# A change to a kernel

A Trainium2 kernel in Tile. Each change is traced through the code before it is run; then its result is given, and at the end why.

## The inputs

From the reference program:

~~~python
D_MODEL = 1024
BATCH = 1
SEQ = 1024
DEPTH = 1
MIX_WIDTH = D_MODEL
GLA_WIDTH = MIX_WIDTH // 2
CONV_WIDTH = MIX_WIDTH - GLA_WIDTH
GLA_HEADS = 4
GLA_DV = GLA_WIDTH // GLA_HEADS
GLA_DK = GLA_DV // 2
GLA_KEY_WIDTH = GLA_HEADS * GLA_DK
GATE_RANK = 16
GATE_TAU = 16.0
CHUNK = 64
CONV_GROUPS = 8
CONV_K = 3
D_FF = 2816
EPS = 1e-6
SPLIT_SIZES = (GLA_KEY_WIDTH,
               GLA_KEY_WIDTH,
               GLA_WIDTH,
               GLA_WIDTH,
               GATE_RANK,
               CONV_WIDTH,
               CONV_WIDTH,
               CONV_WIDTH)
SPLIT_POINTS = tuple(int(v) for v in np.cumsum(SPLIT_SIZES)[:-1])
PROJ_WIDTH = int(sum(SPLIT_SIZES))
kernel_name = "hymba_style_gla_shortconv_macaron"
_drawn_inputs = setup_inputs
def setup_inputs(seed: int = 0) -> dict:
    key = jax.random.key(seed)
    ks = jax.random.split(key, 20)
    f32 = jnp.float32
    def nrm(k, shape, fan_in):
        return jax.random.normal(k, shape, f32) * (fan_in ** -0.5)
    def gain(k, shape):
        return 1.0 + 0.02 * jax.random.normal(k, shape, f32)
    return {
        "x": jax.random.normal(ks[0], (BATCH, SEQ, D_MODEL), f32),
        "ffn1_norm": gain(ks[1], (DEPTH, D_MODEL)),
        "ffn1_w_gate": nrm(ks[2], (DEPTH, D_MODEL, D_FF), D_MODEL),
        "ffn1_w_up": nrm(ks[3], (DEPTH, D_MODEL, D_FF), D_MODEL),
        "ffn1_w_down": nrm(ks[4], (DEPTH, D_FF, D_MODEL), D_FF),
        "mix_norm": gain(ks[5], (DEPTH, D_MODEL)),
        "w_in": nrm(ks[6], (DEPTH, D_MODEL, PROJ_WIDTH), D_MODEL),
        "w_a2": nrm(ks[7], (DEPTH, GATE_RANK, GLA_KEY_WIDTH), GATE_RANK),
        "b_a": 0.01 * jax.random.normal(ks[8], (DEPTH, GLA_KEY_WIDTH), f32),
        "gla_out_norm": gain(ks[9], (DEPTH, GLA_DV)),
        "conv_w": nrm(ks[10], (DEPTH, CONV_K, CONV_WIDTH), CONV_K),
        "w_out": nrm(ks[11], (DEPTH, MIX_WIDTH, D_MODEL), MIX_WIDTH),
        "ffn2_norm": gain(ks[12], (DEPTH, D_MODEL)),
        "ffn2_w_gate": nrm(ks[13], (DEPTH, D_MODEL, D_FF), D_MODEL),
        "ffn2_w_up": nrm(ks[14], (DEPTH, D_MODEL, D_FF), D_MODEL),
        "ffn2_w_down": nrm(ks[15], (DEPTH, D_FF, D_MODEL), D_FF),
        "final_norm": gain(ks[16], (D_MODEL,)),
    }
def setup_inputs(seed=0):
    import zlib
    import numpy as np
    out = dict(_drawn_inputs(seed))
    spreads = {}
    factors = {'ffn1_norm': 4.558,
     'b_a': 23.446,
     'gla_out_norm': 34.388,
     'ffn2_norm': 8.0,
     'final_norm': 8.177}
    for name, (base, spread) in spreads.items():
        noise = np.random.default_rng([zlib.crc32(name.encode()), seed]).standard_normal(out[name].shape)
        drawn = base * np.exp(spread * noise) if base else spread * noise
        out[name] = __import__('jax').numpy.asarray(drawn.astype(out[name].dtype))
    for name, factor in factors.items():
        out[name] = (out[name] * factor).astype(out[name].dtype)
    return out
~~~

## The kernel

This version passes the check below. Parts that the changes do not touch are left out, as marked.

~~~python
from collections import deque
from contextlib import ExitStack
import numpy as np
import concourse.bass as bass
import concourse.tile as tile
from concourse import mybir
from concourse._compat import with_exitstack
F32 = mybir.dt.float32
F32R = mybir.dt.float32r
I32 = mybir.dt.int32
AF = mybir.ActivationFunctionType
ALU = mybir.AluOpType
P = 128
D = 1024
T = 1024
KT = D // P
HALF = 512
DFF = 2816
NF = DFF // P
H = 4
DK = 64
LEVELS = (64, 32, 16, 8, 4, 2, 1)
EPS = 1e-6
TAU = 16.0
GRP = {"q": 0, "k": 1, "g": 2, "u": 4, "b": 6, "c": 8}
OPS = {1: ("L11", "R11"), 2: ("L12", "R21"), 3: ("L22", "S4"), 4: ("T4", "R22"),
       5: ("T1", "S1"), 6: ("T2", "S2"), 7: ("T3", "S3")}
UPS = (1, 5, 6, 2, 7, 3, 4)
DOWN = (1, 2, 6, 3, 7, 5, 4)
PASSES = ((0, 0), (0, 1), (1, 0))
@with_exitstack
def trunk(ctx: ExitStack, tc: tile.TileContext, a, out):
    nc = tc.nc
    ctx.enter_context(nc.allow_non_contiguous_dma(reason="small layouts"))
    cp = ctx.enter_context(tc.tile_pool(name="cp", bufs=1))
    wp = ctx.enter_context(tc.tile_pool(name="wp", bufs=1))
    xp = ctx.enter_context(tc.tile_pool(name="xp", bufs=1, side="right"))
    rp = ctx.enter_context(tc.tile_pool(name="rp", bufs=1, side="right"))
    hp = ctx.enter_context(tc.tile_pool(name="hp", bufs=4))
    uid = [0]
    def nm(s):
        uid[0] += 1
        return f"{s}_{uid[0]}"
    BUFS = {"wo": 5, "wr": 4, "wt": 2, "ao": 3, "t2": 14}
    WIDE = {"wo": 1024, "wr": 1024, "ao": 1024, "t2": 512}
    def room(tag, name, dt=F32):
        return (wp if tag in ("wo", "ao") else rp).tile([P, WIDE[tag]], dt, tag=tag, bufs=BUFS[tag], name=nm(name))
    def t2(name):
        return room("t2", name)
    V, G, S = nc.vector, nc.gpsimd, nc.scalar
    def sub(eng, o, x, y):
        eng.tensor_tensor(o, x, y, op=ALU.subtract)
    def add(eng, o, x, y):
        eng.tensor_tensor(o, x, y, op=ALU.add)
    def split(src, hi, lo, eng=None):
        S.copy(hi, src)
        sub(eng or V, lo, src, hi.bitcast(F32))
    def operand(tag, name, src, eng=None):
        t = room(tag, name, F32R)
        split(src, t[:, 0:512], t[:, 512:1024], eng)
        return t
    used = {"wo": 0, "wr": 0, "wt": 0}
    todo, ready = deque(), {}
    def room_for(tag):
        def take():
            if used[tag] >= BUFS[tag]:
                return False
            used[tag] += 1
            return True
        return take
    def always():
        return True
    def pump(n=None):
        while todo and n != 0:
            n = n and n - 1
            tag, step = todo[0]
            if not tag():
                return
            todo.popleft()
            step()
    def free(tag, n=1):
        used[tag] -= n
        assert used[tag] >= 0
    def need(key):
        if key not in ready:
            pump()
        return ready[key]
    def plan(key, src, order):
        st = {}
        where = {"L11": (0, 0), "T1": (0, 0), "L21": (0, 1), "T3": (0, 1), "L22": (1, 0), "L12": (1, 1)}
        left = {0: {"T1", "T3"}, 1: {"L22", "L12"}, "t": {"T4"}}
        def at(name):
            if name in ("T2", "T4"):
                return st["t"]
            i, c = where[name]
            return st[i][:, c * 512:(c + 1) * 512]
        def part(name):
            def go():
                ready[key, name] = operand("wo", "w", at(name))
                for i, s in left.items():
                    if name in s:
                        s.remove(name)
                        if not s:
                            free("wt" if i == "t" else "wr")
            todo.append((room_for("wo"), go))
        def sums(i):
            def go():
                if i == 2:
                    st["t"] = t2("T")
                x, y = {1: ("L21", "L11"), 2: ("L22", "T1"), 3: ("L22", "L21"), 4: ("L12", "T2")}[i]
                sub(V if i in (2, 4) else G, at(f"T{i}"), at(x), at(y))
            todo.append((room_for("wt") if i == 2 else always, go))
        load(st, src)
        part("L11")
        for i in (1, 2, 3):
            sums(i)
        for p in order[1:]:
            part(OPS[p][0])
            if p == 6:
                sums(4)
    def load(st, src):
        def go(i):
            st[i] = room("wr", "raw")
            nc.sync.dma_start(out=st[i], in_=src[i])
        for i in range(2):
            todo.append((room_for("wr"), lambda i=i: go(i)))
    def plan_plain(key, src, order, home=None, when=None):
        st = {}
        def part(n, name, i, c):
            def go():
                x = st[i][:, c * 512:(c + 1) * 512]
                if home:
                    if n == 0:
                        st["home"] = home()
                    t = st["home"][:, n, :]
                    split(x, t[:, 0:512], t[:, 512:1024])
                    ready[key, name] = t
                else:
                    ready[key, name] = operand("wo", "w", x)
                if name in ("L22", "L12" if order[1] == "L21" else "L21"):
                    free("wr")
            todo.append((when or room_for("wo"), go))
        load(st, src)
        where = {"L11": (0, 0), "L12": (1, 1), "L21": (0, 1), "L22": (1, 0)}
        for n, name in enumerate(order):
            part(n, name, *where[name])
    def plan_unit(src):
        st = {}
        key = ("u", units[0])
        units[0] += 1
        def load():
            st[0] = room("wr", "raw")
            nc.sync.dma_start(out=st[0], in_=src)
        def high():
            st[1] = room("wo", "whi", F32R)
            S.copy(st[1], st[0])
        def low():
            lo = room("wo", "wlo", F32R)
            sub(V, lo, st[0], st[1].bitcast(F32))
            free("wr")
            ready[key] = (st[1], lo)
        todo.extend([(room_for("wr"), load), (room_for("wo"), high), (room_for("wo"), low)])
    units, taken = [0], [0]
    def take():
        u = need(("u", taken[0]))
        taken[0] += 1
        return u
    def retire():
        free("wo", 2)
    clock, later = [0.0], []
    def spawn(gen, wait=0.0):
        later.append([clock[0] + wait, gen])
    def tick(us):
        pump()
        clock[0] += us
        for e in list(later):
            if e[0] <= clock[0]:
                w = next(e[1], None)
                if w is None:
                    later.remove(e)
                else:
                    e[0] = clock[0] + w
    def finish():
        while later:
            tick(100.0)
    nhalf = cp.tile([P, 4], F32, name="nhalf")
    V.memset(nhalf, -0.5)
    warm = cp.tile([P, 1], F32, name="warm")
    S.activation(warm, nhalf[:, 0:1], AF.Silu)
    ones = cp.tile([P, P], F32, name="ones")
    V.memset(ones, 1.0)
    ident = cp.tile([P, P], F32, name="ident")
    gains = cp.tile([P, 4, KT], F32, name="gains")
    w_a1 = cp.tile([P, KT, 16], F32, name="w_a1")
    xs = [xp.tile([P, T], F32, tag=f"x{k}", name=f"x{k}") for k in range(KT)]
    def xh(k, n):
        return xs[k][:, n * HALF:(n + 1) * HALF]
    tiny = ctx.enter_context(tc.tile_pool(name="tiny", bufs=2))
    ctx.enter_context(tc.tile_pool(name="pad", bufs=1)).tile([P, 16], F32, name="pad")
    def rstd_of(ss, n):
        ms = tiny.tile([P, 4], F32, tag="ms", name=nm("ms"))
        G.tensor_scalar_add(ms[:, :n], ss[:, :n], EPS)
        r = tiny.tile([P, 4], F32, tag="rs", name=nm("rs"))
        G.tensor_tensor(r[:, :n], ms[:, :n], nhalf[:, :n], op=ALU.pow)
        return r
    class Norm:
        def __init__(self, c, w=HALF, chain=None):
            self.c, self.w, self.n, self.chain, self.sums = c, w, w // P, chain, []
        def x(self, k):
            return xs[k][:, self.c:self.c + self.w]
        def square(self, k):
            q = t2("sq")[:, :self.w]
            S.activation(q, self.x(k), AF.Square, scale=D ** -0.5)
            return q
        def add(self, k):
            q, sums = self.square(k), self.sums
            if k < 1 + (self.chain is None):
                sums.append(q)
            elif self.chain:
                add(self.chain, sums[0], sums[0], q)
            else:
                i = k % 2 if k < 6 else 0
                add((V, G)[i], sums[i], sums[i], q)
                if k == 6:
                    add(V, sums[0], sums[0], sums.pop())
        def stat(self, st, q, start, stop):
            for j in range(self.n):
                nc.tensor.matmul(st[j], q[:, j * P:(j + 1) * P], ones[:, 0:2], start=start, stop=stop)
        def fin(self, bank, keep=True, waits=(2.7, 1.3), fill=lambda: None):
            n = self.n
            st = bank("st")
            self.stat([st[:, 2 * j:2 * j + 2] for j in range(n)], self.sums[0], True, True)
            ss = tiny.tile([P, 8], F32, tag="st", name=nm("ss"))
            fill()
            V.tensor_scalar_add(ss[:, 0:2 * n], st[:, 0:2 * n], EPS)
            r = tiny.tile([P, 4], F32, tag="rs", name=nm("rs"))
            G.tensor_tensor(r[:, :n], ss.rearrange("p (j c) -> p j c", c=2)[:, :n, 0], nhalf[:, :n], op=ALU.pow)
            fill()
            yield waits[0]
            dg = t2("dg")[:, :self.w]
            V.tensor_tensor(dg.rearrange("p (j c) -> p j c", j=n), ident.unsqueeze(1).to_broadcast([P, n, P]),
                            r[:, :n].unsqueeze(2).to_broadcast([P, n, P]), op=ALU.mult)
            yield waits[1]
            rp = bank("rb")[:, :self.w]
            nc.tensor.matmul(rp, ones, dg, start=True, stop=True)
            self.r = rp
            if keep:
                self.r = t2("rb")[:, :self.w]
                S.copy(self.r, rp)
            fill()
        def raw(self, o, g, k):
            V.scalar_tensor_tensor(o, self.x(k), gains[:, g, k:k + 1], self.r, op0=ALU.mult, op1=ALU.mult)
    def product(ps, lt, r, start):
        n, last = 0, 3 * len(r) - 1
        for k, rk in enumerate(r):
            for i, j in PASSES:
                c = 512 * i + k * P
                nc.tensor.matmul(ps, lt[:, c:c + P], rk[j], start=(start and n == 0), stop=(n == last),
                                 skip_group_check=True)
                n += 1
    def part_of(lt, j):
        return lt[:, j * P:(j + 1) * P], lt[:, 512 + j * P:512 + (j + 1) * P]
    class Ffn:
        def __init__(self, i, g):
            self.i, self.g = i, g
            self.raws, self.h, self.acts, self.pool, self.start = {}, {}, {}, None, None
        def weights(self):
            w, wd = a[f"ffn{self.i}_w"], a[f"ffn{self.i}_wd"]
            by_k = ("L11", "L21", "L12", "L22")
            plan_plain((self.i, "f", 0), w[0], by_k)
            plan_plain((self.i, "f", 1), w[1], by_k, lambda: self.place("S3", [P, 4, 1024]), lambda: self.pool is not None)
            for f in range(2, NF):
                plan((self.i, "f", f), w[f], UPS)
                if f % 2 == 0:
                    plan((self.i, "d", f // 2 - 1), wd[f // 2 - 1], DOWN)
            plan_plain((self.i, "d", NF // 2 - 1), wd[NF // 2 - 1], ("L11", "L12", "L21", "L22"))
        def left(self, item, p):
            return need(((self.i,) + item, OPS[p][0]))
        def bank(self, i):
            return self.pp.tile([P, 512], F32, tag=f"B{i}", name=nm("ps"))
        def bank_norm(self, s):
            return self.bank({"st": 7, "rb": 6}[s])
        def place(self, s, shape=[P, 2, 4, HALF]):
            if s in ("S2", "S3", "S4"):
                return self.pool.tile(shape, F32R, tag=s, name=nm(s))
            return hp.tile(shape, F32R, tag="h", name=nm(s))
        def right(self, name, s):
            self.h[name] = self.place(s)
        def part(self, s, k, src):
            split(src, self.h[s][:, 0, k, :], self.h[s][:, 1, k, :])
        def half0(self, norm):
            raws, prev = self.raws, None
            for i in range(9):
                q, k = divmod(i, 4)
                if i < 8:
                    if k == 0:
                        self.right(("R11", "R21")[q], "R")
                    if q == 0:
                        if k < 3:
                            t = room("ao", "hraw")
                            raws[0, k], raws[1, k] = t[:, 0:512], t[:, 512:1024]
                        else:
                            raws[0, k], raws[1, k] = t2("hraw"), t2("hraw")
                    norm.raw(raws[q, k], self.g, i)
                if prev:
                    self.part(*prev)
                    yield 1.3
                prev = ("R11", "R21")[q % 2], k, raws.get((q, k))
        def half1(self, norm):
            raws = self.raws
            self.right("R12", "S4")
            self.right("R22", "R")
            r = {}
            for q in range(2):
                for k in range(4):
                    r[q, k] = t2("hraw")
                    norm.raw(r[q, k], self.g, 4 * q + k)
                    self.part(("R12", "R22")[q], k, r[q, k])
                yield 3.0
            self.right("S1", "R")
            self.right("S2", "S2")
            for k in range(4):
                add(V, r[1, k], r[0, k], r[1, k])
                self.part("S1", k, r[1, k])
                sub(V, r[1, k], r[1, k], raws[0, k])
                self.part("S2", k, r[1, k])
                sub(G, raws[0, k], raws[0, k], r[0, k])
                sub(G, raws[1, k], raws[1, k], r[1, k])
                yield 3.0
        def half1_end(self):
            for q in range(2):
                self.right(("S3", "S4")[q], ("S3", "S4")[q])
                for k in range(4):
                    self.part(("S3", "S4")[q], k, self.raws[q, k])
                    if k % 2:
                        yield 2.7
            self.raws.clear()
        def r_of(self, s):
            t = self.h[s]
            return [(t[:, 0, k, :], t[:, 1, k, :]) for k in range(4)]
        def plain(self):
            for n in range(2):
                for f in range(2):
                    pss = [self.bank(4 * n + 2 * f + m) for m in range(2)]
                    for q in range(2):
                        lts = [need(((self.i, "f", f), f"L{m + 1}{q + 1}")) for m in range(2)]
                        for k, rk in enumerate(self.r_of(f"R{q + 1}{n + 1}")):
                            for m in range(2):
                                for t, (i, j) in enumerate(PASSES):
                                    c = 512 * i + k * P
                                    nc.tensor.matmul(pss[m], lts[m][:, c:c + P], rk[j],
                                                     start=(q == 0 and k == 0 and t == 0),
                                                     stop=(q == 1 and k == 3 and t == 2))
                            if k < 3:
                                tick(1.36)
                        if q:
                            sg = t2("sg")
                            S.activation(sg, pss[0], AF.Silu)
                            V.tensor_tensor(sg, sg, pss[1], op=ALU.mult)
                            self.acts[f] = self.acts.get(f, ()) + (sg,)
                        if n and f == 0:
                            free("wo", 2)
                        tick(1.36)
        def ups(self, f, pre=None):
            b = 4 * (f % 2)
            st = {"a": b, "b": b + 1, "c": b + 2, "e": b + 3}
            def bk(s):
                st[s] = self.bank(st[s])
                return st[s]
            for p in UPS:
                lt, r = self.left(("f", f), p), self.r_of(OPS[p][1])
                if p == 1:
                    product(bk("a"), lt, r, True)
                    S.copy(bk("b"), st["a"])
                elif p == 5:
                    product(bk("e"), lt, r, True)
                    p5 = t2("p5")
                    S.copy(p5, st["e"])
                elif p == 6:
                    product(st["b"], lt, r, False)
                    S.copy(bk("c"), st["b"])
                elif p == 2:
                    product(st["a"], lt, r, False)
                    u0 = t2("act")
                    S.activation(u0, st["a"], AF.Silu)
                elif p == 7:
                    product(st["c"], lt, r, False)
                    u1 = t2("act")
                    add(V, u1, st["c"], p5)
                elif p == 3:
                    product(st["b"], lt, r, False)
                    add(V, st["b"], st["b"], p5)
                    V.tensor_tensor(u0, u0, st["b"], op=ALU.mult)
                else:
                    product(st["c"], lt, r, False)
                    g1 = t2("sg")
                    S.activation(g1, st["c"], AF.Silu)
                    V.tensor_tensor(u1, u1, g1, op=ALU.mult)
                free("wo")
                tick(2.72)
                if pre and p in (6, 7):
                    next(pre, None)
            self.acts[f] = (u0, u1)
        def xadd(self, d, n, ps):
            V.scalar_tensor_tensor(xh(d, n), ps, 0.5, xh(d, n), op0=ALU.mult, op1=ALU.add)
        def pre(self, g):
            (r11, r12), (r21, r22) = self.acts.pop(2 * g), self.acts.pop(2 * g + 1)
            s1, s2 = t2("S1"), t2("S2")
            def op(x):
                return lambda: operand("ao", "act", x)
            self.rights = rs = []
            rs += [op(r11)(), op(r21)()]
            yield
            add(V, s1, r12, r22)
            sub(V, s2, s1, r11)
            sub(G, r21, r21, s2)
            sub(G, r12, r11, r12)
            rs += [op(s2)(), op(r21), op(r12), op(s1), op(r22)]
            yield
        def down(self, g):
            a0, b0 = [0, 3, 1, 2], [4, 7, 5, 6]
            av, bv = {}, {}
            for n, p in enumerate(DOWN):
                lt, rt = self.left(("d", g), p), self.rights[n]
                r = [(rt[:, 0:512], rt[:, 512:1024])]
                for j in range(4):
                    l4 = part_of(lt, j)
                    if p == 1:
                        av[j] = self.bank(a0[j])
                        self.prod1(av[j], l4, r, True)
                        bv[j] = self.bank(b0[j])
                        S.copy(bv[j], av[j])
                    elif p == 2:
                        self.prod1(av[j], l4, r, False)
                        self.xadd(j, 0, av[j])
                    elif p == 6:
                        self.prod1(bv[j], l4, r, False)
                        av[j] = self.bank(a0[j])
                        S.copy(av[j], bv[j])
                    elif p == 3:
                        self.prod1(bv[j], l4, r, False)
                        self.xadd(4 + j, 0, bv[j])
                    elif p == 7:
                        self.prod1(av[j], l4, r, False)
                        self.xadd(4 + j, 1, av[j])
                    elif p == 5:
                        bv[j] = self.bank(b0[j])
                        self.prod1(bv[j], l4, r, True)
                        t = t2("dx")
                        S.mul(t, bv[j], 0.5)
                        for i in range(2):
                            add(G, xh(4 + j, i), xh(4 + j, i), t)
                    else:
                        self.prod1(av[j], l4, r, False)
                        self.xadd(j, 1, av[j])
                if n + 3 < len(DOWN):
                    self.rights[n + 3] = self.rights[n + 3]()
                free("wo")
                tick(2.72)
        def prod1(self, ps, l2, r, start):
            for n, (i, j) in enumerate(PASSES):
                nc.tensor.matmul(ps, l2[i], r[0][j], start=(start and n == 0), stop=(n == 2), skip_group_check=True)
        def down_last(self, after, ranges):
            g = NF // 2 - 1
            (r11, r12), (r21, r22) = self.acts.pop(2 * g), self.acts.pop(2 * g + 1)
            key = ((self.i,) + ("d", g))
            m = 0
            rts = [[operand("ao", "act", x) for x in (r11, r21)], [operand("ao", "act", r12), None]]
            for n, (c, w) in enumerate(ranges):
                h, o = divmod(c, HALF)
                for d in range(KT):
                    if n == 1 and d == 0:
                        rts[1][1] = operand("ao", "act", r22)
                    ps = self.bank((0, 1, 2, 3, 4, 5)[m % 6])[:, :w]
                    m += 1
                    for q in range(2):
                        lt = need((key, f"L{1 + d // 4}{1 + q}"))
                        l2 = part_of(lt, d % 4)
                        for k, (i, j) in enumerate(PASSES):
                            nc.tensor.matmul(ps, l2[i], rts[h][q][:, 512 * j + o:512 * j + o + w],
                                             start=(q == 0 and k == 0), stop=(q == 1 and k == 2))
                    xv = xs[d][:, c:c + w]
                    V.scalar_tensor_tensor(xv, ps, 0.5, xv, op0=ALU.mult, op1=ALU.add)
                    after(n, d)
                    if n == len(ranges) - 1 and d % 4 == 3:
                        free("wo", 2)
                    tick(1.36 * w / HALF)
        def run(self, after, shut, ranges):
            since = here()
            self.plain()
            for _ in self.side:
                pass
            spawn(self.half1_end())
            if self.start:
                behind(self.start)
            for f in range(2, NF):
                g = f // 2 - 1
                if f % 2:
                    self.ups(f)
                else:
                    self.ups(f, self.pre(g))
                    self.down(g)
            shut()
            in_order(since, nc.tensor)
            self.end = here()
            self.down_last(after, ranges)
    def mixer_plans():
        def group(name, i=0):
            for kh in range(2):
                plan_unit(a["w_fm"][GRP[name] + i, kh])
        def conv(i):
            for name in "cub":
                group(name, i)
# ... lines 514 to 530 left out
    class Mixer:
        def __init__(self, es):
            pool = lambda n, b, **k: es.enter_context(tc.tile_pool(name=n, bufs=b, reuse_waits="tile", **k))
            self.gp, self.sp = pool("gp", 9), pool("sp", 2)
            self.pp = pool("pp", 8, space=bass.MemoryType.PSUM)
            cp = pool("mc", 1)
            for name, shape, dt in (("masks", [P, len(LEVELS), 64], I32), ("ind", [P, 2], F32), ("b_a", [P, 2], F32),
                                    ("gla_out_norm", [P, 1], F32), ("conv_w", [P, 4, 3], F32), ("w_a2", [32, 256], F32)):
                t = cp.tile(shape, dt, name=name)
                setattr(self, name, t)
                if name != "w_a2":
                    nc.sync.dma_start(out=t, in_=a[name])
                else:
                    for i in range(2):
                        nc.sync.dma_start(out=t[16 * i:16 * i + 16, :], in_=a[name])
            self.state = cp.tile([P, 2, 256], F32, name="state")
            self.carry = cp.tile([P, 4, 2], F32, name="carry")
            G.memset(self.state, 0.0)
        def bank(self, s):
            return self.pp.tile([P, 512], F32, tag="ps", name=nm(s))
        def gl(self, s, dt=F32):
            return self.gp.tile([P, 1024], dt, tag="g", name=nm(s))
        def small(self, shape, tag):
            return self.sp.tile(shape, F32, tag=tag, name=nm(tag))
# ... lines 555 to 596 left out
        def project_fm(self, name, h):
            dst = self.gl(name)
            def done(f, ps):
                S.mul(dst[:, f * 512:(f + 1) * 512], ps, DK ** -0.5 if name == "q" else 1.0)
            self.proj(h, done)
            return dst
# ... lines 603 to 617 left out
        def project_g(self, sg, h):
            for i in range(2):
                s = self.gl("g")
                def done(f, ps):
                    S.activation(s[:, f * 512:(f + 1) * 512], ps, AF.Silu)
                self.proj(h, done)
                sg.append(s)
        def short_conv(self, z, i, h, n):
            cu = []
            def gate(f, ps):
                t = self.small([P, 514], "cu")
                S.copy(t[:, 2:514], ps)
                cu.append(t)
            def value(f, ps):
                ft, t = 2 * i + f, cu[f]
                V.tensor_tensor(t[:, 2:514], ps, t[:, 2:514], op=ALU.mult)
# ... lines 634 to 640 left out
                for j in (1, 0):
                    V.scalar_tensor_tensor(zv, t[:, j:j + 512], self.conv_w[:, ft, j:j + 1], zv,
                                           op0=ALU.mult, op1=ALU.add)
            def out(f, ps):
                zv = z[:, f * 512:(f + 1) * 512]
                V.tensor_tensor(zv, ps, zv, op=ALU.mult)
            for done in (gate, value, out):
                self.proj(h, done)
        def in_h(self, name):
            t = hp.tile([P, 4, 1024], F32R, tag="h", name=nm(name))
            return [t[:, i, :] for i in range(2)], [t[:, 2 + i, :] for i in range(2)]
        def gla_scores(self, at, q, k, b):
# ... lines 653 to 658 left out
            for li, s in enumerate(LEVELS + (None,)):
# ... lines 660 to 668 left out
                    def blk(t):
                        return t.rearrange("p (n s) -> p n s", s=2 * s)
# ... lines 671 to 682 left out
                if s is not None:
                    V.tensor_tensor(zb[:, :, 0:s], zb[:, :, 0:s], blk(k)[:, :, 0:s], op=ALU.mult)
                    for hh in range(2):
                        pr = slice(DK * hh, DK * hh + DK)
                        def second(t):
                            return t[pr].rearrange("p (m n s) -> p m n s", m=8, s=2 * s)[:, :, :, s:]
                        dst = zq[pr].rearrange("p (m h n s) -> p m h n s", m=8, h=2, s=s)[:, :, hh]
# ... lines 690 to 769 left out
        def gla_gate(self, os_, sg, c):
            pt = self.bank("ot")
            for h in range(H):
                o = (c % 2) * 512 + h * P
                nc.tensor.transpose(pt[:, h * P:(h + 1) * P], os_[c // 2][:, o:o + P], ident)
            for i in range(2):
                sv = sg[i].rearrange("p (h c) -> p h c", h=2)[:, :, c * P:(c + 1) * P]
                V.scalar_tensor_tensor(sv, pt[:, i * 256:(i + 1) * 256].rearrange("p (h c) -> p h c", h=2),
                                               self.gla_out_norm[:, 0:1], sv, op0=ALU.mult, op1=ALU.mult)
# ... lines 779 to 795 left out
        def conv_parts(self, r):
            yield 5.0
            hi, lo = self.in_h("z")
            for i in range(2):
                split(r["z"][i], hi[i], lo[i])
                if i == 0:
                    yield 5.0
            r["zact"] = hi, lo
        def mix(self, n, h, front):
            r = {x: [] for x in ("at", "prep", "v", "z", "g", "o")}
            def conv(i):
                r["z"].append(room("ao", "z"))
                self.short_conv(r["z"][i], i, h, n)
# ... lines 809 to 821 left out
            return r
        def out_proj(self, n, act, after=None):
            for dh in range(2):
                pss = [self.bank("dn") for _ in range(4)]
# ... lines 826 to 840 left out
    def norm_h(norm, h, bank, keep=True):
        yield from norm.fin(bank, keep)
        hi, lo = (hp.tile([P, KT, HALF], F32R, tag="h", name=nm("h")) for _ in range(2))
        h += [hi, lo]
        prev = None
        for k in range(KT + 1):
            if k < KT:
                raw = t2("hraw")
                norm.raw(raw, 1, k)
            if prev is not None:
                split(prev, hi[:, k - 1, :], lo[:, k - 1, :])
                yield 1.3
            prev = raw
    def in_order(since, *engines):
        prev, es = {}, [e.engine for e in engines]
        for i in nc.cur_bb.bb.instructions[since:]:
            if i.engine not in es:
                continue
            if i.engine in prev:
                tc.add_manual_dep(i, prev[i.engine], mybir.DependencyInfo(
                    mybir.DependencyClass.NoSync, mybir.DependencyReason.DATA), reason="order")
            prev[i.engine] = i.name
        return here(), prev
    def here():
        return len(nc.cur_bb.bb.instructions)
    def behind(start):
        since, prev = start
        for i in nc.cur_bb.bb.instructions[since:]:
            if i.engine in (V.engine, S.engine, G.engine) and i.engine in prev:
                tc.add_manual_dep(i, prev[i.engine], mybir.DependencyInfo(
                    mybir.DependencyClass.NoSync, mybir.DependencyReason.DATA), reason="order")
    psum = lambda es, n: es.enter_context(tc.tile_pool(name=n, bufs=1, space=bass.MemoryType.PSUM, reuse_waits="tile"))
    side = lambda es, n: es.enter_context(tc.tile_pool(name=n, bufs=1, reuse_waits="tile"))
    f1, f2 = Ffn(1, 0), Ffn(2, 2)
    n1 = [Norm(0, chain=V), Norm(HALF, chain=G)]
    n2 = [Norm(0), Norm(HALF, chain=G)]
    n3 = [Norm(0), Norm(HALF)]
    tail = [(0, HALF), (HALF, 256), (HALF + 256, 256)]
    n4 = [Norm(*tail[0]), Norm(*tail[1]), Norm(*tail[2], chain=V)]
    halves = [(0, HALF), (HALF, HALF)]
    f1.weights()
    mixer_plans()
    f2.weights()
    eh, ep = ExitStack(), ExitStack()
    f1.pool = side(eh, "h1")
    f1.pp = psum(ep, "p1")
    for k in range(KT):
        nc.sync.dma_start(out=xh(k, 0), in_=a["x"][k * P:(k + 1) * P, 0:HALF])
    nc.sync.dma_start(out=gains, in_=a["gains"])
    nc.sync.dma_start(out=ident, in_=a["ident"])
    pump(2)
    for k in range(KT):
        n1[0].add(k)
    begin = n1[0].fin(f1.bank_norm, False)
    next(begin)
    pump(2)
    next(begin)
    next(begin, None)
    pump(4)
    for k in range(KT):
        nc.sync.dma_start(out=xh(k, 1), in_=a["x"][k * P:(k + 1) * P, HALF:T])
    nc.sync.dma_start(out=w_a1, in_=a["w_a1"])
    for k, _ in enumerate(f1.half0(n1[0])):
        if k >= 4:
            pump(1)
        n1[1].add(k)
    f1.start = in_order(0, nc.tensor, V, S, G)
    def second(f, norm, wait):
        yield wait
        yield from norm.fin(f.bank_norm)
        yield from f.half1(norm)
    f1.side = second(f1, n1[1], 8.0)
    spawn(f1.side)
    pump()
    hm = [[], []]
    def to_mix(n, d):
        n2[n].add(d)
        if n == 0 and d == KT - 1:
            spawn(norm_h(n2[0], hm[0], f1.bank_norm, False), 4.0)
    f1.run(to_mix, eh.close, halves)
    finish()
    in_order(f1.end, nc.tensor, V, S, G)
    ep.close()
    em = ExitStack()
    m = Mixer(em)
    spawn(norm_h(n2[1], hm[1], m.bank), 3.0)
    m0 = m.mix(0, hm[0], False)
    m0["room"] = lambda: m.in_h("o")
    spawn(m.conv_parts(m0))
    m1 = m.mix(1, hm[1], True)
    m1["room"] = lambda: ([m.gl("o", F32R) for _ in range(2)], [m.gl("o", F32R) for _ in range(2)])
    spawn(m.conv_parts(m1))
    to_ffn2 = lambda n, d: n3[n].add(d)
    m.out_proj(0, m0["zact"])
    m.out_proj(0, m0["act"], to_ffn2)
    def begin_ffn2():
        yield 2.0
        yield from n3[0].fin(m.bank)
        yield from f2.half0(n3[0])
    spawn(begin_ffn2())
    m.out_proj(1, m1["zact"])
    assert "act" in m1
    m.out_proj(1, m1["act"], to_ffn2)
    finish()
    em.close()
    f2.pool = side(eh, "h2")
    f2.pp = psum(ep, "p2")
    f2.side = second(f2, n3[1], 0.0)
    spawn(f2.side)
    def store(n, k, y):
        c, w = tail[n]
        eng = (nc.sync, nc.scalar)[k // 2 % 2]
        eng.dma_start(out=out[k * P:(k + 2) * P, c:c + w].rearrange("(i p) c -> p i c", p=P), in_=y)
    def scaled(n, k):
        c, w = tail[n]
        y = room("wr", "y")[:, :2 * w].rearrange("p (i c) -> p i c", i=2)
        for i in range(2):
            n4[n].raw(y[:, i, :], 3, k + i)
            if i == 0:
                yield
        store(n, k, y)
        yield
    def first():
        yield from n4[0].fin(f2.bank_norm)
        for k in range(0, KT, 2):
            y = room("wr", "y")
            for i in range(2):
                xg, yv = t2("xg"), y[:, i * HALF:(i + 1) * HALF]
                S.mul(xg, n4[0].x(k + i), gains[:, 3, k + i:k + i + 1])
                G.tensor_tensor(yv, xg, n4[0].r, op=ALU.mult)
            store(0, k, y.rearrange("p (i c) -> p i c", i=2))
            yield 1.3
    def second_range():
        yield from n4[1].fin(f2.bank_norm, False, (2.0, 1.3))
# ... lines 975 to 985 left out
            def fill():
                for y in ys[:2]:
                    next(y)
                del ys[:2]
# ... lines 990 to 999 left out
def _constants():
    j = np.arange(P)[:, None]
    masks = np.zeros((P, len(LEVELS), 64), np.int32)
    for li, s in enumerate(LEVELS):
        i = (np.arange(64) // s) * 2 * s
        masks[:, li, :] = (j >= i[None]) & (j < i[None] + s)
    ind = np.zeros((P, 2), np.float32)
    ind[:DK, 0] = 1
    ind[DK:, 1] = 1
    return {"ident": np.eye(P, dtype=np.float32), "masks": masks, "ind": ind}
def _cut(w, kper, cols):
    n = w.shape[1] // cols
    return w.reshape(KT // kper, kper, P, n, cols).transpose(3, 0, 2, 1, 4).reshape(n, KT // kper, P, kper * cols)
def _up_blocks(gate, up):
    g, u = (w.reshape(2, 4, P, NF, P).transpose(0, 3, 2, 1, 4).reshape(2, NF, P, 512) for w in (gate, up))
    return np.stack([np.concatenate([g[0], u[0]], axis=2), np.concatenate([u[1], g[1]], axis=2)], axis=1)
def _down_blocks(wd):
    w = wd.reshape(NF // 2, 2, P, D)
    return np.stack([w[:, 0], np.concatenate([w[:, 1, :, 512:], w[:, 1, :, :512]], axis=2)], axis=1)
def kernel(**inputs):
# ... lines 1020 to 1024 left out
    gains = np.stack([i[g].reshape(KT, P) for g in ("ffn1_norm", "mix_norm", "ffn2_norm", "final_norm")])
# ... lines 1026 to 1043 left out
    aps = {k: nc.dram_tensor(f"in_{k}", v.shape, mybir.dt.from_np(v.dtype), kind="ExternalInput").ap()
           for k, v in arr.items()}
    out = nc.dram_tensor("out_0", (D, T), F32, kind="ExternalOutput").ap()
# ... lines 1047 to 1051 left out
~~~

## The check

Each version is built for the chip and then run in the instruction-level simulator with its race detector on. The run must end, and the outputs must be finite and agree with the reference within bounds. A version can fail by a data race, a semaphore race, a deadlock, NaN or inf, wrong values, a read of memory that it has not written, or a refusal by the build. The simulator fills memory that was never written with NaN and refuses most reads of bytes that still belong to an earlier tile. Tile gives a tile its slot at its first write; tiles of one tag take their slots in the order in which the code first writes them, while other ready work may be reordered; a deadlock over slots is found when the kernel is built.

## Change 1, to the kernel above

~~~diff
--- before.py
+++ after.py
@@ -118,13 +118,13 @@
             part(OPS[p][0])
             if p == 6:
                 sums(4)
-    def load(st, src):
+    def load(st, src, queue=nc.sync):
         def go(i):
             st[i] = room("wr", "raw")
-            nc.sync.dma_start(out=st[i], in_=src[i])
+            queue.dma_start(out=st[i], in_=src[i])
         for i in range(2):
             todo.append((room_for("wr"), lambda i=i: go(i)))
-    def plan_plain(key, src, order, home=None, when=None):
+    def plan_plain(key, src, order, home=None, when=None, queue=nc.sync):
         st = {}
         def part(n, name, i, c):
             def go():
@@ -140,7 +140,7 @@
                 if name in ("L22", "L12" if order[1] == "L21" else "L21"):
                     free("wr")
             todo.append((when or room_for("wo"), go))
-        load(st, src)
+        load(st, src, queue)
         where = {"L11": (0, 0), "L12": (1, 1), "L21": (0, 1), "L22": (1, 0)}
         for n, name in enumerate(order):
             part(n, name, *where[name])
@@ -186,7 +186,6 @@
     nhalf = cp.tile([P, 4], F32, name="nhalf")
     V.memset(nhalf, -0.5)
     warm = cp.tile([P, 1], F32, name="warm")
-    S.activation(warm, nhalf[:, 0:1], AF.Silu)
     ones = cp.tile([P, P], F32, name="ones")
     V.memset(ones, 1.0)
     ident = cp.tile([P, P], F32, name="ident")
@@ -206,14 +205,21 @@
     class Norm:
         def __init__(self, c, w=HALF, chain=None):
             self.c, self.w, self.n, self.chain, self.sums = c, w, w // P, chain, []
+            self.homes, self.late = {}, []
+        def room(self, s):
+            return self.homes[s] if s in self.homes else t2(s)[:, :self.w]
         def x(self, k):
             return xs[k][:, self.c:self.c + self.w]
         def square(self, k):
-            q = t2("sq")[:, :self.w]
+            q = self.room(f"sq{k}" if self.homes else "sq")
             S.activation(q, self.x(k), AF.Square, scale=D ** -0.5)
             return q
         def add(self, k):
-            q, sums = self.square(k), self.sums
+            self.late.append((k, self.square(k)))
+            if k:
+                self.sum()
+        def sum(self):
+            (k, q), sums = self.late.pop(0), self.sums
             if k < 1 + (self.chain is None):
                 sums.append(q)
             elif self.chain:
@@ -228,6 +234,8 @@
                 nc.tensor.matmul(st[j], q[:, j * P:(j + 1) * P], ones[:, 0:2], start=start, stop=stop)
         def fin(self, bank, keep=True, waits=(2.7, 1.3), fill=lambda: None):
             n = self.n
+            while self.late:
+                self.sum()
             st = bank("st")
             self.stat([st[:, 2 * j:2 * j + 2] for j in range(n)], self.sums[0], True, True)
             ss = tiny.tile([P, 8], F32, tag="st", name=nm("ss"))
@@ -237,7 +245,7 @@
             G.tensor_tensor(r[:, :n], ss.rearrange("p (j c) -> p j c", c=2)[:, :n, 0], nhalf[:, :n], op=ALU.pow)
             fill()
             yield waits[0]
-            dg = t2("dg")[:, :self.w]
+            dg = self.room("dg")
             V.tensor_tensor(dg.rearrange("p (j c) -> p j c", j=n), ident.unsqueeze(1).to_broadcast([P, n, P]),
                             r[:, :n].unsqueeze(2).to_broadcast([P, n, P]), op=ALU.mult)
             yield waits[1]
@@ -245,7 +253,7 @@
             nc.tensor.matmul(rp, ones, dg, start=True, stop=True)
             self.r = rp
             if keep:
-                self.r = t2("rb")[:, :self.w]
+                self.r = self.room("rb")
                 S.copy(self.r, rp)
             fill()
         def raw(self, o, g, k):
@@ -263,13 +271,18 @@
     class Ffn:
         def __init__(self, i, g):
             self.i, self.g = i, g
-            self.raws, self.h, self.acts, self.pool, self.start = {}, {}, {}, None, None
+            self.raws, self.h, self.acts, self.pool, self.norms = {}, {}, {}, None, None
         def weights(self):
             w, wd = a[f"ffn{self.i}_w"], a[f"ffn{self.i}_wd"]
             by_k = ("L11", "L21", "L12", "L22")
-            plan_plain((self.i, "f", 0), w[0], by_k)
+            plan_plain((self.i, "f", 0), w[0], by_k, queue=nc.scalar if self.i == 1 else nc.sync)
             plan_plain((self.i, "f", 1), w[1], by_k, lambda: self.place("S3", [P, 4, 1024]), lambda: self.pool is not None)
-            for f in range(2, NF):
+            first = 2
+            if self.i == 1:
+                first = 3
+                plan_plain((self.i, "f", 2), w[2], by_k, lambda: hp.tile([P, 4, 1024], F32R, tag="h", name=nm("L")), always)
+                plan((self.i, "d", 0), wd[0], DOWN)
+            for f in range(first, NF):
                 plan((self.i, "f", f), w[f], UPS)
                 if f % 2 == 0:
                     plan((self.i, "d", f // 2 - 1), wd[f // 2 - 1], DOWN)
@@ -361,6 +374,161 @@
                         if n and f == 0:
                             free("wo", 2)
                         tick(1.36)
+        def block(self, f, n, rights):
+            pss = [self.bank(b) for b in (((0, 1), (2, 3), (4, 5)), ((6, 7), (0, 1), (5, 6)))[n][f]]
+            for q in range(2):
+                lts = [need(((self.i, "f", f), f"L{m + 1}{q + 1}")) for m in range(2)]
+                for k, rk in enumerate(self.r_of(rights[q])):
+                    for m in range(2):
+                        for t, (i, j) in enumerate(PASSES):
+                            c = 512 * i + k * P
+                            nc.tensor.matmul(pss[m], lts[m][:, c:c + P], rk[j],
+                                             start=(q == 0 and k == 0 and t == 0),
+                                             stop=(q == 1 and k == 3 and t == 2))
+                    if n and f == 0 and k == 3:
+                        free("wo", 2)
+                    yield pss
+        def opening(self, n0, n1, load1):
+            h, raws, r = self.h, {}, {}
+            X, R1 = ("X11", "X21"), ("R12", "R22")
+            h["X11"], h["X21"] = self.place("S2"), self.place("S4")
+            for norm in (n0, n1):
+                t = hp.tile([P, 2, 4, HALF], F32, tag="h", name=nm("sq"))
+                norm.homes.update({f"sq{k}": t[:, k // 4, k % 4, :] for k in range(KT)})
+            def some(b, n):
+                for _ in range(n):
+                    ps = next(b)
+                return ps
+            def xpart(k):
+                t, g = h[X[k // 4]], gains[:, self.g, k:k + 1]
+                S.mul(t[:, 0, k % 4, :], xh(k, 0), g)
+                V.scalar_tensor_tensor(t[:, 1, k % 4, :], xh(k, 0), g, t[:, 0, k % 4, :].bitcast(F32),
+                                       op0=ALU.mult, op1=ALU.subtract)
+            def gated(pss, n):
+                o = t2("act")
+                if n == 0:
+                    V.tensor_tensor(o, pss[0], n0.r, op=ALU.mult)
+                    V.tensor_tensor(pss[1], pss[1], n0.r, op=ALU.mult)
+                S.activation(o, o if n == 0 else pss[0], AF.Silu)
+                yield
+                V.tensor_tensor(o, o, pss[1], op=ALU.mult)
+                yield o
+            def chain(*steps):
+                for k in range(4 + len(steps) - 1):
+                    for i, step in enumerate(steps):
+                        if 0 <= k - i < 4:
+                            step(k - i)
+            def parts(s, src, make=None):
+                t = h[s]
+                def first(k):
+                    if make:
+                        make(k)
+                    S.copy(t[:, 0, k, :], src(k))
+                def second(k):
+                    sub(V, t[:, 1, k, :], src(k), t[:, 0, k, :].bitcast(F32))
+                chain(first, second)
+            w = self.bank(7)
+            for i in range(14):
+                nc.tensor.matmul(w[:, 0:P], ones, ones, start=True, stop=True)
+            pump(1)
+            xpart(0)
+            pump(1)
+            for k in range(1, KT):
+                xpart(k)
+                if k in (2, 3):
+                    pump(1)
+            pump(2)
+            load1()
+            a0 = self.block(0, 0, X)
+            ps00 = some(a0, 8)
+            pump(2)
+            a1 = self.block(1, 0, X)
+            some(a1, 2)
+            for k in range(KT):
+                n0.add(k)
+                if k == 5:
+                    pump(2)
+            some(a1, 1)
+            fin = n0.fin(self.bank_norm)
+            for k in range(3):
+                n1.add(k)
+            next(fin)
+            some(a1, 2)
+            n1.add(3)
+            next(fin)
+            n1.add(4)
+            some(a1, 1)
+            next(fin, None)
+            for k in range(5, KT):
+                n1.add(k)
+            pump(6)
+            act00 = gated(ps00, 0)
+            next(act00)
+            ps10 = some(a1, 2)
+            fin = n1.fin(self.bank_norm)
+            next(fin)
+            act10 = gated(ps10, 0)
+            a = [next(act00)]
+            b = self.block(2, 0, X)
+            some(b, 2)
+            next(act10)
+            next(fin)
+            a.append(next(act10))
+            some(b, 1)
+            next(fin, None)
+            ps20 = some(b, 5)
+            self.right("R11", "R")
+            for q in range(2):
+                t = room("ao", "hraw")
+                raws[0, 2 * q], raws[0, 2 * q + 1] = t[:, 0:512], t[:, 512:1024]
+            parts("R11", lambda k: raws[0, k], lambda k: n0.raw(raws[0, k], self.g, k))
+            for q in range(2):
+                self.right(R1[q], "R")
+                for k in range(4):
+                    r[q, k] = t2("hraw")
+                if q:
+                    act20 = gated(ps20, 0)
+                    next(act20)
+                parts(R1[q], lambda k: r[q, k], lambda k: n1.raw(r[q, k], self.g, 4 * q + k))
+                if q:
+                    a.append(next(act20))
+            ps01 = some(self.block(0, 1, R1), 8)
+            h["S3"], h["R21"] = h["X21"], h["X11"]
+            parts("S3", lambda k: r[0, k], lambda k: sub(V, r[0, k], raws[0, k], r[0, k]))
+            act = gated(ps01, 1)
+            next(act)
+            for k in range(4):
+                sub(V, r[1, k], r[1, k], r[0, k])
+            c = [next(act)]
+            ps11 = some(self.block(1, 1, R1), 8)
+            for k in range(4):
+                raws[1, k] = t2("hraw")
+            parts("R21", lambda k: raws[1, k], lambda k: n0.raw(raws[1, k], self.g, 4 + k))
+            for k in range(4):
+                sub(V, raws[1, k], raws[1, k], r[1, k])
+            self.right("S1", "S3")
+            act = gated(ps11, 1)
+            next(act)
+            pump(4)
+            parts("S1", lambda k: raws[0, k], lambda k: add(V, raws[0, k], raws[0, k], r[1, k]))
+            c.append(next(act))
+            self.acts[0], self.acts[1] = (a[0], c[0]), (a[1], c[1])
+            pre = self.pre(0)
+            next(pre)
+            ps21 = some(self.block(2, 1, R1), 8)
+            act = gated(ps21, 1)
+            next(act)
+            next(pre)
+            self.acts[2] = (a[2], next(act))
+            def rest():
+                self.right("S2", "R")
+                parts("S2", lambda k: r[1, k])
+                yield 2.7
+                self.right("S4", "R")
+                parts("S4", lambda k: raws[1, k])
+                yield
+            spawn(rest())
+            return in_order(0, nc.tensor, V, S, G)
         def ups(self, f, pre=None):
             b = 4 * (f % 2)
             st = {"a": b, "b": b + 1, "c": b + 2, "e": b + 3}
@@ -487,13 +655,16 @@
                     tick(1.36 * w / HALF)
         def run(self, after, shut, ranges):
             since = here()
-            self.plain()
-            for _ in self.side:
-                pass
-            spawn(self.half1_end())
-            if self.start:
-                behind(self.start)
-            for f in range(2, NF):
+            if self.norms:
+                start = self.opening(*self.norms)
+                self.down(0)
+                behind(start)
+            else:
+                self.plain()
+                for _ in self.side:
+                    pass
+                spawn(self.half1_end())
+            for f in range(3 if self.norms else 2, NF):
                 g = f // 2 - 1
                 if f % 2:
                     self.ups(f)
@@ -872,7 +1043,7 @@
     psum = lambda es, n: es.enter_context(tc.tile_pool(name=n, bufs=1, space=bass.MemoryType.PSUM, reuse_waits="tile"))
     side = lambda es, n: es.enter_context(tc.tile_pool(name=n, bufs=1, reuse_waits="tile"))
     f1, f2 = Ffn(1, 0), Ffn(2, 2)
-    n1 = [Norm(0, chain=V), Norm(HALF, chain=G)]
+    n1 = [Norm(0, chain=V), Norm(HALF, chain=V)]
     n2 = [Norm(0), Norm(HALF, chain=G)]
     n3 = [Norm(0), Norm(HALF)]
     tail = [(0, HALF), (HALF, 256), (HALF + 256, 256)]
@@ -884,34 +1055,22 @@
     eh, ep = ExitStack(), ExitStack()
     f1.pool = side(eh, "h1")
     f1.pp = psum(ep, "p1")
-    for k in range(KT):
-        nc.sync.dma_start(out=xh(k, 0), in_=a["x"][k * P:(k + 1) * P, 0:HALF])
-    nc.sync.dma_start(out=gains, in_=a["gains"])
-    nc.sync.dma_start(out=ident, in_=a["ident"])
+    def load_x(n):
+        for k in range(KT):
+            nc.sync.dma_start(out=xh(k, n), in_=a["x"][k * P:(k + 1) * P, n * HALF:(n + 1) * HALF])
+    def load1():
+        nc.sync.dma_start(out=ident, in_=a["ident"])
+        load_x(1)
+        nc.sync.dma_start(out=w_a1, in_=a["w_a1"])
+    nc.scalar.dma_start(out=gains, in_=a["gains"])
     pump(2)
-    for k in range(KT):
-        n1[0].add(k)
-    begin = n1[0].fin(f1.bank_norm, False)
-    next(begin)
-    pump(2)
-    next(begin)
-    next(begin, None)
-    pump(4)
-    for k in range(KT):
-        nc.sync.dma_start(out=xh(k, 1), in_=a["x"][k * P:(k + 1) * P, HALF:T])
-    nc.sync.dma_start(out=w_a1, in_=a["w_a1"])
-    for k, _ in enumerate(f1.half0(n1[0])):
-        if k >= 4:
-            pump(1)
-        n1[1].add(k)
-    f1.start = in_order(0, nc.tensor, V, S, G)
+    load_x(0)
+    S.activation(warm, nhalf[:, 0:1], AF.Silu)
+    f1.norms = (*n1, load1)
     def second(f, norm, wait):
         yield wait
         yield from norm.fin(f.bank_norm)
         yield from f.half1(norm)
-    f1.side = second(f1, n1[1], 8.0)
-    spawn(f1.side)
-    pump()
     hm = [[], []]
     def to_mix(n, d):
         n2[n].add(d)
~~~

### Trace

1. The hunks, in order.
- `load` and `plan_plain` take a queue. Ffn 1's block 0 loads go to `nc.scalar`.
- The `warm` activation moves after the loads.
- `Norm` gains `homes`, `late` and `room`. Each sum is delayed by one `add` and flushed in `fin`. `dg` and `rb` go through `room`.
- `weights` for Ffn 1: block 2 becomes plain, with its home in an `h` tile, followed by plan `("d",0)`. The loop then starts at 3.
- New `block` and `opening` touch PSUM tags B0..B7, `h` (4 slots), the pool tags S2/S3/S4, `ao` (3 slots) and `t2` (14 slots).
- `run` calls `opening`, then `down(0)`, then `behind(start)`.
- The driver loads x through `load_x` and `load1`, and `n1[1]` is chained on V.

2. Are `add`, `sum` and `fin` consistent? `add(0)` only queues. `add(k)` queues k and sums k-1. `fin` drains k=7 before reading `self.sums[0]`. For `n2[0]`, `n2[1]` and `n3`, all eight adds precede `fin`. For `n4`, some callers are in partly left out code (`last`) and are not guessed at. With `homes` set, `room("sq3")` finds its view, while `room("dg")` and `room("rb")` fall through to `t2`. This closes.

3. Are weights ready before their reads? The todo list holds six entries for each of f0, f1 and f2: two loads and four parts. The pumps are 2 in the driver, then 1, 1, 1, 1 and 2 before `load1`, which makes 8. Then come 2, 2 and 6, for a total of 18. Block 0's four parts are entries 3 to 6, done before `block(0, 0, X)`, and any shortfall is covered by `need`, which pumps. The `wo` count is 4 for f0, and `free("wo", 2)` runs twice in `block(0,1)`, giving 0. `pump(4)` then takes d0's two loads, `L11` and `sums(1)`. `sums(2)`, which takes a `t2` tile "T", is not reached inside `opening`.

4. PSUM banks. The blocks with n=0 use (0,1), (2,3), (4,5). The norms use 7 for `st` and 6 for `rb`. The blocks with n=1 use (6,7), (0,1), (5,6). Both norms copy `rb` out with `keep=True`, so bank 6 is free for `block(0,1)`. Bank 5 goes to `block(2,1)` after `act20` has multiplied `ps20`. No two of these tiles are needed at once in one bank. `V.tensor_tensor(pss[1], pss[1], n0.r)` has one PSUM input and an fp32 output, which the Trainium skill's PSUM page allows.

5. The `h` tag. In order: sq0, sq1, L, R11, R12, R22, then S2 and S4 in `rest`. R12 and R22 take the slots of sq0 and sq1, both summed by then. S2 and S4 take those of L and R12, since no entry of `OPS` names R12. R21 rewrites X11 and S3 rewrites X21 after `ps20 = some(b, 5)`. S1 takes pool tag S3 after `block(1,1)`, the last reader of f1's weights. Slots suffice here.

6. The `ao` tag. `raws[0,*]` hold two of three slots until `S1` is formed. The first `next(pre)` takes the third and then one of those released. `op(s2)` takes the other. This closes.

7. The `t2` tag has 14 slots. How many are live along the code?
- After both `fin`s: rb0, rb1, act00, act10 = 4 (`dg` is transient).
- The `r[0,k]` writes make 8, the `r[1,k]` writes make 12, and act20 makes 13.
- rb1 dies after the R22 raws: 12. `gated(ps01, 1)` makes 13.
- `sub(V, r[1, k], r[1, k], r[0, k])` is the last read of `r[0,k]`: 9. It leaves rb0, three n=0 acts, c0 and four `r[1,k]`.
- The four `raws[1,k]` make 13. rb0 dies after the R21 raws: 12.
- `gated(ps11, 1)` makes 13. The first `next(pre)` writes only `ao`: 13.
- `gated(ps21, 1)` makes 14, because `next(act)` writes it with `S.activation`.

8. The next line is the second `next(pre)`, whose first instruction is `add(V, s1, r12, r22)`, with `s1 = t2("S1")`. Is any slot free by then? The holders are:
- a[0], c[0], a[1], c[1], which are r11, r12, r21, r22. The add itself reads r12 and r22, and the lines after it read r11 (`sub(V, s2, s1, r11)`) and r21.
- a[2] and the ps21 act, kept in `self.acts[2]` for `pre(1)`.
- `r[1,0..3]`, still to be read by `parts("S2", lambda k: r[1, k])`.
- `raws[1,0..3]`, still to be read by `parts("S4", ...)`.

That is 4+2+4+4 = 14. `s1` is the fifteenth, and `s2` would be the sixteenth.

9. Could the scheduler run the S2 part early and so free an `r[1,k]`? `rest` is spawned after `next(pre)`, and its instructions are emitted in the ticks of `down(0)`. `return in_order(0, nc.tensor, V, S, G)` chains every V, S and G instruction of `opening` on its engine. `behind(start)` then makes every later V, S and G instruction follow the last of that chain on its own engine. The last V entry is the multiply in the final `next(act)`, behind the `s1` add. The last S entry is the `S.copy` of `op(s2)`, which reads `s2` and so needs `s1`. The first S2 copy is on S and the S2 subtract is on V, so both stand behind the blocked add. The cycle is: the `s1` add needs a slot, the slot needs the readers of `r[1,k]`, and those readers need the `s1` add.

10. Could a miscount save it? `raws[0,*]` were already counted in `ao`, the squares in `h`, and both `rb` tiles as dead. Every other name is a separate `t2` call with tag "t2". The in-place updates of `r[1,k]` and `raws[1,k]` keep the same tiles. One spare tile would be needed for `s1` and another for `s2` before r11 is released, and none exists. The old flow avoided this by ending `half1_end` through ticks before the even block's `pre`.

11. Remaining places. The matmuls on `ones` read a tile already memset. The local `a` in `opening` shadows nothing it uses. `gains` is loaded before `xpart(0)`, and Tile orders that read. None of these faults earlier.

12. Weighing. The only fault found is the slot cycle on `t2`, and it holds on every schedule that the manual edges allow. It should appear while the kernel is built, before any value is computed. The forecast is a deadlock over `t2` slots at the write of `s1`.

Verdict before the run: it deadlocks (chance of passing: 10 in 100).

### Result

The version deadlocked.

~~~text
DeadlockException: Deadlock detected!
Tile raw_121_953 (needed by I-954, InstDMACopy from kernel.py::124) is waiting for a slot of tag 'wr' of pool 'rp' (bufs=4); all of that tag's slots are held by raw_63_612, raw_64_614, raw_92_778, raw_93_780.
Tile S1_66_633 (needed by I-693, InstTensorTensor from kernel.py::54) is waiting for a slot of tag 't2' of pool 'rp' (bufs=14); all of that tag's slots are held by act_28_328, act_34_369, act_51_453, act_54_532, act_62_610, act_72_691, hraw_47_449, hraw_48_450, hraw_49_451, hraw_50_452, hraw_57_589, hraw_58_590, hraw_59_591, hraw_60_592.
If the tiles on a line above must be live at the same time, raise bufs= for their tag or give some of them another tag.
  line 1206, in kernel: with tile.TileContext(nc, schedule_with_timeline_sim=True) as tc:
~~~

## Trying a fix

Steps 8 and 9 found it: `S1_66_633` is `s1`; the six `act` names are `a`, `c` and `self.acts[2]`, `hraw_47` to `hraw_50` are `r[1, k]`, and `hraw_57` to `hraw_60` are `raws[1, k]`. The `wr` line follows from the stalled engines. S2 must precede `s1`.

~~~diff
--- before.py
+++ after.py
@@ -519,10 +519,9 @@
             act = gated(ps21, 1)
             next(act)
+            self.right("S2", "R")
+            parts("S2", lambda k: r[1, k])
             next(pre)
             self.acts[2] = (a[2], next(act))
             def rest():
-                self.right("S2", "R")
-                parts("S2", lambda k: r[1, k])
-                yield 2.7
                 self.right("S4", "R")
                 parts("S4", lambda k: raws[1, k])
~~~

The S2 copies and subtracts now precede the `s1` add, so four of the 14 `t2` slots return and `s1` and `s2` make 12. S2's `h` slot comes from `L` or R12, both last read by `block(2, 1)`, already issued. S4 stays in `rest`; at the first tick of `down(0)` ten tiles plus one or two "T" tiles fit. The main risk is a later fault, in values or left-out lines, that the deadlock hid. Chance of passing: 82 in 100.

The patched version passed the check.

The run confirms the cure: S2's readers of `r[1, k]` now precede the `s1` add. It was not run on a chip. "S2 must precede `s1`" is too strong: emitting S4 first would also return slots. "Ten tiles" is wrong: `op(r21)` has run by the first tick of `down(0)`, so nine remain.

## Why change 1 failed

The rule that decides this is the builder's: a tile takes its slot at its first write, and a slot returns after the last use of the tile that holds it. A cycle closes when every tile that holds a slot of the tag has its last use ordered behind the waiting write. Here manual edges do that for the eight `hraw` tiles. Before the change, the ticks of `ups(2)` had emitted all four pairs of `half1_end` by the second `next(pre)`, so the `hraw` readers stood ahead of `s1`.

On a chip. The build stops while the instructions are being ordered, so no program exists and nothing reaches a chip.

The trace in hindsight. The forecast was right. Steps 7 to 9 decided it: their list of the 14 `t2` holders agrees with the message.

Step 7 has the order wrong where it puts the `act20` write after the `r[1,k]` writes: `next(act20)` comes before the `parts` call that writes them. The total of 13 is the same.

Step 10 is false where it says the old flow worked "by ending `half1_end` through ticks before the even block's `pre`". Ticks for p = 1, 5 and 6 emit three of its four pairs, and then the first `next(pre)` runs. The fourth comes in the tick of p = 2, before the second `next(pre)`, which is the one that writes `s1`.

Step 9 overstates `behind(start)` where it says that every later V, S and G instruction gets the edge: the call comes after `self.down(0)` and reaches only instructions recorded by then. Both parts of `rest` were among them, so the cycle stands.

Step 2 left the `n4` callers open as left out. The trace named no second fault, and the patched version showed none in the check.

To carry over. When a change moves the first writes of tiles, or pins the order with manual edges, count the live tiles of each tag at each first write. Where no slot is free, check that some holder's last use is not ordered behind the write that needs the slot.
